# Start-up of the first feed-forward phase: order of the x-tile loads, first weight pair and raw-weight prefetch

A Trainium2 kernel in Tile, reviewed for correctness before it was run.

## The reference

~~~python
import math
import jax
import jax.numpy as jnp
from jax import lax
import numpy as np
D_MODEL = 1024
BATCH = 1
SEQ = 1024
DEPTH = 1
PLE_DIM = 256
D_FF = 2816
SSM_GROUP_CH = 16
SSM_GROUPS = 32
D_SSM = SSM_GROUPS * SSM_GROUP_CH
SSM_STATE = 64
GMLP_HEADS = 8
GMLP_HEAD_DIM = 64
D_GMLP = GMLP_HEADS * GMLP_HEAD_DIM
CHUNK = 128
D_IN = D_SSM + 2 * D_GMLP + 2 * D_MODEL
LN_EPS = 1e-5
DEEPNORM_ALPHA = (2.0 * DEPTH) ** 0.25
DEEPNORM_BETA = (8.0 * DEPTH) ** -0.25
kernel_name = "hybrid_s5_gmlp_macaron_deepnorm"
def _layer_norm(x, g, b):
    xf = x.astype(jnp.float32)
    mu = jnp.mean(xf, axis=-1, keepdims=True)
    var = jnp.mean(jnp.square(xf - mu), axis=-1, keepdims=True)
    y = (xf - mu) * lax.rsqrt(var + LN_EPS) * g.astype(jnp.float32) + b.astype(jnp.float32)
    return y.astype(x.dtype)
def _swiglu(x, w_in, w_out):
    h = x @ w_in
    gate, up = jnp.split(h, 2, axis=-1)
    return (jax.nn.silu(gate) * up) @ w_out
def _complex_affine_combine(e1, e2):
    a1r, a1i, b1r, b1i = e1
    a2r, a2i, b2r, b2i = e2
    ar = a2r * a1r - a2i * a1i
    ai = a2r * a1i + a2i * a1r
    br = a2r * b1r - a2i * b1i + b2r
    bi = a2r * b1i + a2i * b1r + b2i
    return (ar, ai, br, bi)
def _s5_branch(u, lam_re, lam_im, log_dt, b_re, b_im, c_re, c_im, d_skip, glu_w, glu_b):
    bsz, seq, _ = u.shape
    f32 = jnp.float32
    ug = u.reshape(bsz, seq, SSM_GROUPS, SSM_GROUP_CH).astype(f32)
    dt = jnp.exp(log_dt.astype(f32))[:, None]
    lre = lam_re.astype(f32)
    lim = lam_im.astype(f32)
    mag = jnp.exp(lre * dt)
    ab_re = mag * jnp.cos(lim * dt)
    ab_im = mag * jnp.sin(lim * dt)
    nr = ab_re - 1.0
    ni = ab_im
    den = lre * lre + lim * lim
    coef_re = ((nr * lre + ni * lim) / den)[..., None]
    coef_im = ((ni * lre - nr * lim) / den)[..., None]
    bre = b_re.astype(f32)
    bim = b_im.astype(f32)
    bb_re = coef_re * bre - coef_im * bim
    bb_im = coef_re * bim + coef_im * bre
    bu_re = jnp.einsum('blgi,gpi->blgp', ug, bb_re)
    bu_im = jnp.einsum('blgi,gpi->blgp', ug, bb_im)
    a_re = jnp.broadcast_to(ab_re, bu_re.shape)
    a_im = jnp.broadcast_to(ab_im, bu_im.shape)
    _, _, h_re, h_im = lax.associative_scan(
        _complex_affine_combine, (a_re, a_im, bu_re, bu_im), axis=1)
    y = (jnp.einsum('gip,blgp->blgi', c_re.astype(f32), h_re)
         - jnp.einsum('gip,blgp->blgi', c_im.astype(f32), h_im))
    y = y.reshape(bsz, seq, D_SSM).astype(u.dtype) + d_skip * u
    y = jax.nn.gelu(y)
    return y * jax.nn.sigmoid(y @ glu_w + glu_b)
def _gmlp_branch(z_u, z_v, ln_g, ln_b, w_s, b_s):
    bsz, seq, _ = z_v.shape
    n_chunks = seq // CHUNK
    u = jax.nn.gelu(z_u)
    v = _layer_norm(jax.nn.gelu(z_v), ln_g, ln_b)
    vh = v.reshape(bsz, n_chunks, CHUNK, GMLP_HEADS, GMLP_HEAD_DIM)
    causal = jnp.tril(jnp.ones((CHUNK, CHUNK), dtype=bool))
    ws = jnp.where(causal[None], w_s, 0.0)
    s = jnp.einsum('hts,bcshd->bcthd', ws, vh) + b_s.T[:, :, None]
    return u * s.reshape(bsz, seq, D_GMLP)
def setup_inputs(seed: int = 0) -> dict:
    key = jax.random.key(seed)
    ks = jax.random.split(key, 40)
    f32 = jnp.float32
    def nrm(k, shape, scale):
        return jax.random.normal(k, shape, f32) * scale
    def gain(k, shape):
        return 1.0 + 0.02 * jax.random.normal(k, shape, f32)
    def bias(k, shape):
        return 0.02 * jax.random.normal(k, shape, f32)
    L = DEPTH
    x = jax.random.normal(ks[0], (BATCH, SEQ, D_MODEL), f32)
    p = jax.random.normal(ks[1], (DEPTH, BATCH, SEQ, PLE_DIM), f32)
    ffn1_w_in = nrm(ks[2], (L, D_MODEL, 2 * D_FF), D_MODEL ** -0.5)
    ffn1_w_out = nrm(ks[3], (L, D_FF, D_MODEL), D_FF ** -0.5 * DEEPNORM_BETA)
    ln1_g = gain(ks[4], (L, D_MODEL))
    ln1_b = bias(ks[5], (L, D_MODEL))
    mix_w_in = nrm(ks[6], (L, D_MODEL, D_IN), D_MODEL ** -0.5)
    n_idx = jnp.arange(SSM_STATE, dtype=f32)
    ssm_lambda_re = -0.5 + 0.01 * jax.random.normal(ks[7], (L, SSM_GROUPS, SSM_STATE), f32)
    ssm_lambda_im = (math.pi * n_idx)[None, None, :] + 0.01 * jax.random.normal(
        ks[8], (L, SSM_GROUPS, SSM_STATE), f32)
    ssm_log_dt = jax.random.uniform(ks[9], (L, SSM_GROUPS), f32,
                                    minval=math.log(1e-3), maxval=math.log(1e-1))
    b_scale = (2.0 * SSM_GROUP_CH) ** -0.5
    c_scale = (2.0 * SSM_STATE) ** -0.5
    ssm_b_re = nrm(ks[10], (L, SSM_GROUPS, SSM_STATE, SSM_GROUP_CH), b_scale)
    ssm_b_im = nrm(ks[11], (L, SSM_GROUPS, SSM_STATE, SSM_GROUP_CH), b_scale)
    ssm_c_re = nrm(ks[12], (L, SSM_GROUPS, SSM_GROUP_CH, SSM_STATE), c_scale)
    ssm_c_im = nrm(ks[13], (L, SSM_GROUPS, SSM_GROUP_CH, SSM_STATE), c_scale)
    ssm_d = nrm(ks[14], (L, D_SSM), 1.0)
    ssm_glu_w = nrm(ks[15], (L, D_SSM, D_SSM), D_SSM ** -0.5)
    ssm_glu_b = bias(ks[16], (L, D_SSM))
    gmlp_ln_g = gain(ks[17], (L, D_GMLP))
    gmlp_ln_b = bias(ks[18], (L, D_GMLP))
    gmlp_w_s = nrm(ks[19], (L, GMLP_HEADS, CHUNK, CHUNK), CHUNK ** -0.5)
    gmlp_b_s = 1.0 + 0.02 * jax.random.normal(ks[20], (L, GMLP_HEADS, CHUNK), f32)
    up_a = nrm(ks[21], (L, D_SSM, D_MODEL), D_SSM ** -0.5)
    up_b = nrm(ks[22], (L, D_GMLP, D_MODEL), D_GMLP ** -0.5)
    mix_w_out = nrm(ks[23], (L, D_MODEL, D_MODEL), D_MODEL ** -0.5 * DEEPNORM_BETA)
    ln2_g = gain(ks[24], (L, D_MODEL))
    ln2_b = bias(ks[25], (L, D_MODEL))
    ffn2_w_in = nrm(ks[26], (L, D_MODEL, 2 * D_FF), D_MODEL ** -0.5)
    ffn2_w_out = nrm(ks[27], (L, D_FF, D_MODEL), D_FF ** -0.5 * DEEPNORM_BETA)
    ln3_g = gain(ks[28], (L, D_MODEL))
    ln3_b = bias(ks[29], (L, D_MODEL))
    ple_w_proj = nrm(ks[30], (L, PLE_DIM, D_MODEL), PLE_DIM ** -0.5 * DEEPNORM_BETA)
    ple_w_gate = nrm(ks[31], (L, D_MODEL, D_MODEL), D_MODEL ** -0.5)
    return {
        "x": x, "p": p,
        "ffn1_w_in": ffn1_w_in, "ffn1_w_out": ffn1_w_out, "ln1_g": ln1_g, "ln1_b": ln1_b,
        "mix_w_in": mix_w_in,
        "ssm_lambda_re": ssm_lambda_re, "ssm_lambda_im": ssm_lambda_im, "ssm_log_dt": ssm_log_dt,
        "ssm_b_re": ssm_b_re, "ssm_b_im": ssm_b_im, "ssm_c_re": ssm_c_re, "ssm_c_im": ssm_c_im,
        "ssm_d": ssm_d, "ssm_glu_w": ssm_glu_w, "ssm_glu_b": ssm_glu_b,
        "gmlp_ln_g": gmlp_ln_g, "gmlp_ln_b": gmlp_ln_b, "gmlp_w_s": gmlp_w_s, "gmlp_b_s": gmlp_b_s,
        "up_a": up_a, "up_b": up_b, "mix_w_out": mix_w_out, "ln2_g": ln2_g, "ln2_b": ln2_b,
        "ffn2_w_in": ffn2_w_in, "ffn2_w_out": ffn2_w_out, "ln3_g": ln3_g, "ln3_b": ln3_b,
        "ple_w_proj": ple_w_proj, "ple_w_gate": ple_w_gate,
    }
def reference(x, p, ffn1_w_in, ffn1_w_out, ln1_g, ln1_b, mix_w_in,
              ssm_lambda_re, ssm_lambda_im, ssm_log_dt, ssm_b_re, ssm_b_im, ssm_c_re, ssm_c_im,
              ssm_d, ssm_glu_w, ssm_glu_b, gmlp_ln_g, gmlp_ln_b, gmlp_w_s, gmlp_b_s,
              up_a, up_b, mix_w_out, ln2_g, ln2_b, ffn2_w_in, ffn2_w_out, ln3_g, ln3_b,
              ple_w_proj, ple_w_gate):
    splits = [D_SSM, D_SSM + D_GMLP, D_SSM + 2 * D_GMLP, D_SSM + 2 * D_GMLP + D_MODEL]
    for i in range(DEPTH):
        x = _layer_norm(DEEPNORM_ALPHA * x + 0.5 * _swiglu(x, ffn1_w_in[i], ffn1_w_out[i]),
                        ln1_g[i], ln1_b[i])
        proj = x @ mix_w_in[i]
        z_a, z_u, z_v, g_a, g_b = jnp.split(proj, splits, axis=-1)
        y_a = _s5_branch(z_a, ssm_lambda_re[i], ssm_lambda_im[i], ssm_log_dt[i],
                         ssm_b_re[i], ssm_b_im[i], ssm_c_re[i], ssm_c_im[i],
                         ssm_d[i], ssm_glu_w[i], ssm_glu_b[i]) @ up_a[i]
        y_b = _gmlp_branch(z_u, z_v, gmlp_ln_g[i], gmlp_ln_b[i],
                           gmlp_w_s[i], gmlp_b_s[i]) @ up_b[i]
        mixed = (jax.nn.sigmoid(g_a) * y_a + jax.nn.sigmoid(g_b) * y_b) @ mix_w_out[i]
        x = _layer_norm(DEEPNORM_ALPHA * x + mixed, ln2_g[i], ln2_b[i])
        x = _layer_norm(DEEPNORM_ALPHA * x + 0.5 * _swiglu(x, ffn2_w_in[i], ffn2_w_out[i]),
                        ln3_g[i], ln3_b[i])
        x = x + jax.nn.sigmoid(x @ ple_w_gate[i]) * (p[i] @ ple_w_proj[i])
    return x
_first_inputs = setup_inputs
def setup_inputs(seed=0):
    import zlib
    import numpy as np
    out = dict(_first_inputs(seed))
    spreads = {}
    factors = {'ln1_g': 2.918,
     'ln1_b': 2.743,
     'ssm_lambda_re': 64.0,
     'ssm_lambda_im': 64.0,
     'ssm_log_dt': 64.0,
     'ssm_b_re': 64.0,
     'ssm_b_im': 64.0,
     'ssm_c_re': 64.0,
     'ssm_c_im': 64.0,
     'ssm_glu_b': 64.0,
     'gmlp_ln_g': 43.29,
     'gmlp_ln_b': 42.954,
     'gmlp_b_s': 29.825,
     'ln2_g': 2.948,
     'ln2_b': 2.892,
     'ln3_g': 7.847,
     'ln3_b': 8.399}
    for name, (base, spread) in spreads.items():
        noise = np.random.default_rng([zlib.crc32(name.encode()), seed]).standard_normal(out[name].shape)
        drawn = base * np.exp(spread * noise) if base else spread * noise
        out[name] = jnp.asarray(drawn.astype(out[name].dtype))
    for name, factor in factors.items():
        out[name] = (out[name] * factor).astype(out[name].dtype)
    return out
_narrow_inputs = setup_inputs
def setup_inputs(seed=0):
    out = dict(_narrow_inputs(seed))
    wider = {'ssm_d': 4.64,
     'ssm_glu_w': 8.25,
     'ssm_glu_b': 12.0,
     'gmlp_ln_g': 4.52,
     'gmlp_ln_b': 4.51,
     'gmlp_b_s': 4.28,
     'up_a': 3.88,
     'ln3_g': 3.08,
     'ln3_b': 3.08}
    for name, times in wider.items():
        mean = out[name].mean()
        out[name] = (mean + times * (out[name] - mean)).astype(out[name].dtype)
    return out
_drawn_inputs = setup_inputs
def setup_inputs(seed=0):
    import zlib
    import numpy as np
    out = dict(_drawn_inputs(seed))
    spreads = {}
    factors = {}
    for name, (base, spread) in spreads.items():
        noise = np.random.default_rng([zlib.crc32(name.encode()), seed]).standard_normal(out[name].shape)
        drawn = base * np.exp(spread * noise) if base else spread * noise
        out[name] = jnp.asarray(drawn.astype(out[name].dtype))
    for name, factor in factors.items():
        out[name] = (out[name] * factor).astype(out[name].dtype)
    return out
~~~

## The kernel before

This version deadlocked:

~~~text
DeadlockException: Deadlock detected!
Tile wr3_260 (needed by I-261, InstDMACopy from kernel.py::135) is waiting for a slot of tag 'raw' of pool 'wraw' (bufs=3); all of that tag's slots are held by wr0_120, wr1_122, wr2_258.
Tile xt_x0_1_B22_292 (needed by I-293, InstMatmult from kernel.py::447) is waiting for a slot of tag 'tr' of pool 'pst' (bufs=2); all of that tag's slots are held by xt_x0_1_B11_270, xt_x0_1_B21_281.
Tile wls0_245 (needed by I-247, InstTensorTensor from kernel.py::61) is waiting for a slot of tag 'lo' of pool 'wsp' (bufs=5); all of that tag's slots are held by wla0_239, xs1_124, xs3_132, xs5_126, xs7_134.
If the tiles on a line above must be live at the same time, raise bufs= for their tag or give some of them another tag.
  line 1073, in kernel: with _tile.TileContext(nc) as tc, tc.manual_schedule(engines={nc.tensor.engine}):
~~~

Parts that the change does not touch are left out, as marked.

~~~python
import math
from contextlib import ExitStack
import concourse.bass as bass
import concourse.tile as tile
from concourse import mybir
from concourse.masks import make_identity
from concourse._compat import with_exitstack
F32 = mybir.dt.float32
F32R = mybir.dt.float32r
I32 = mybir.dt.int32
AF = mybir.ActivationFunctionType
ALU = mybir.AluOpType
PSUM = bass.MemoryType.PSUM
DRAM = bass.MemoryType.DRAM
P = 128
T = 1024
D = 1024
NT = T // P
KD = D // P
FF = 2816
NF = FF // P
HT = T // 2
HK = KD // 2
NG = 32
CH = 16
NS = 64
QS = 8
NCK = T // QS
DS = NG * CH
HEADS = 8
HD = 64
CHUNK = 128
EPS = 1e-5
ALPHA = 2.0 ** 0.25
WBUFS = 5
RAWBUFS = 3
AHEAD = 3
XC = ("B11", "B21", "B22", "T1", "T2", "T3", "T4")
SWEEPS = ((0, 1, 2), (3, 4, 5), (6, 7))
PSWEEPS = ((0, 4, 1), (5, 2, 6), (3, 7))
LN_US = 13.0
MAGIC = 12582912.0
@with_exitstack
def hybrid_layer(ctx, tc, t, out):
    nc = tc.nc
    DVE, ACT, POOL, PE = nc.vector, nc.scalar, nc.gpsimd, nc.tensor
    def pool(name, bufs=1, side="left", **kw):
        return tc.tile_pool(name=name, bufs=bufs, side=side, **kw)
# ... lines 49 to 51 left out
    ps = ctx.enter_context(tc.tile_pool(name="ps", bufs=6, space=PSUM))
    pst = ctx.enter_context(tc.tile_pool(name="pst", bufs=2, space=PSUM))
    dram = ctx.enter_context(tc.tile_pool(name="dram", bufs=1, space=DRAM))
    def bank(name):
        return ps.tile([P, 512], F32, name=name, tag="mm")
    def tbank(name):
        return pst.tile([P, 512], F32, name=name, tag="tr")
# ... lines 59 to 65 left out
    def run_due(due):
        i = 0
        while i < len(put_off):
            if due(put_off[i]):
                put_off.pop(i)[2]()
                i = 0
            else:
                i += 1
    def tick():
        run_due(lambda e: e[0] <= pe_us[0])
    def need_all():
        run_due(lambda e: True)
    def need(*keys):
        run_due(lambda e: e[1] in keys)
    jobs, job_at = [], {}
    made = {}
    def add_job(key, kind, raws):
        job_at[key] = len(jobs)
        jobs.append((key, kind, raws))
    def add_unit(key, pieces):
        add_job(key, "unit", [pieces])
    def cols(w, c0, n):
        return w[:, c0:c0 + n].rearrange("(k p) c -> p k c", p=P)
    w1i, w1o = t["ffn1_w_in"][0], t["ffn1_w_out"][0]
    w2i, w2o = t["ffn2_w_in"][0], t["ffn2_w_out"][0]
    wm, wmo = t["mix_w_in"][0], t["mix_w_out"][0]
    upa, upb = t["up_a"][0], t["up_b"][0]
    wpg, wpp = t["ple_w_gate"][0], t["ple_w_proj"][0]
    def ffn_jobs(nm, w_in, w_out, sweeps):
        for f in range(NF):
            add_job((nm, "h", f), "pair", [[(0, 1024, cols(w_in, f * P, P))], [(0, 1024, cols(w_in, FF + f * P, P))]])
        out_jobs(nm, w_out, NF, sweeps)
    def out_jobs(nm, w_out, n, sweeps):
        for si in range(len(sweeps)):
            for f in range(n):
                add_job((nm, "o", si, f), "out", [[(0, 1024, w_out[f * P:(f + 1) * P, :])]])
    ffn_jobs("f1", w1i, w1o, SWEEPS)
    for nm, c0 in (("zv", 2 * DS), ("za", 0), ("zu", DS)):
        for q in range(4):
            add_unit((nm, q), [(0, 1024, wm[q * 256:(q + 1) * 256, c0:c0 + 512].rearrange("(k p) c -> p k c", p=P))])
    for m in range(KD):
        for nm, c0 in (("ga", 3 * DS), ("gb", 3 * DS + D)):
            add_unit((nm, m), [(0, 1024, cols(wm, c0 + m * P, P))])
    for q in range(2):
        add_unit(("gl", q), [(0, 1024, t["ssm_glu_w"][0][q * 256:(q + 1) * 256, :].rearrange("(k p) c -> p k c", p=P))])
    for m in range(KD):
        add_unit(("up", m), [(0, 512, cols(upa, m * P, P)), (512, 512, cols(upb, m * P, P))])
    out_jobs("mo", wmo, KD, PSWEEPS)
    ffn_jobs("f2", w2i, w2o, SWEEPS)
    for dh in range(2):
        for q in range(4):
            add_unit(("pg", dh, q), [(0, 1024, wpg[q * 256:(q + 1) * 256, dh * 512:(dh + 1) * 512]
                                      .rearrange("(k p) c -> p k c", p=P))])
        add_unit(("pp", dh), [(0, 1024, wpp[:, dh * 512:(dh + 1) * 512].rearrange("(k p) c -> p k c", p=P))])
    loads = [(ji, pieces) for ji, (_, _, raws) in enumerate(jobs) for pieces in raws]
    first_load = {}
    for li, (ji, _) in enumerate(loads):
        first_load.setdefault(ji, li)
    loaded, g_loaded = [], {}
    phase = {}
    def load_raws(upto):
        while len(loaded) <= min(upto, len(loads) - 1):
            i = len(loaded)
            ji, pieces = loads[i]
            raw = wraw_p.tile([P, 1024], F32, name=f"wr{i}", tag="raw")
            for o, n, src in pieces:
                dst = raw[:, o:o + n]
                if len(src.shape) == 3:
                    dst = dst.rearrange("p (k c) -> p k c", c=src.shape[2])
                nc.sync.dma_start(out=dst, in_=src)
            loaded.append(raw)
    def load_g(ji):
        key, kind, _ = jobs[ji]
        if kind == "out" and ji not in g_loaded and key[0] in phase:
            nm, _, si, f = key
            tts = phase[nm]["sweeps"][si]
            g = phase[nm]["graw"].tile([P, 3 * P], F32, name=f"gr_{nm}_{si}_{f}", tag="graw")
            i = 0
            while i < len(tts):
                n = 1
                while i + n < len(tts) and tts[i + n] == tts[i] + n:
                    n += 1
                nc.sync.dma_start(out=g[:, i * P:(i + n) * P], in_=phase[nm]["g_d"][f, :, tts[i] * P:(tts[i] + n) * P])
                i += n
            g_loaded[ji] = g
    n_made = [0]
    def make_jobs(upto):
        while n_made[0] <= min(upto, len(jobs) - 1):
            i = n_made[0]
            key, kind, raws = jobs[i]
            if kind == "pair" and "pair" not in phase or kind == "out" and key[0] not in phase:
                return
            li = first_load[i]
            load_raws(li + len(raws) - 1)
            if kind == "pair":
                made[key] = make_pair(i, loaded[li], loaded[li + 1])
            else:
                hi = wsp_p.tile([P, 1024], F32R, name=f"wh{i}", tag="hi")
                lo = wsp_p.tile([P, 1024], F32R, name=f"wl{i}", tag="lo")
                split(hi, lo, loaded[li])
                made[key] = (hi, lo)
                if kind == "out":
                    load_g(i)
                    g, ph = g_loaded.pop(i), phase[key[0]]
                    gh = ph["ghl"].tile([P, 3 * P], F32R, name=f"gh{i}", tag="gh")
                    gl = ph["ghl"].tile([P, 3 * P], F32R, name=f"gl{i}", tag="gl")
                    n = len(ph["sweeps"][key[2]]) * P
                    split(gh[:, :n], gl[:, :n], g[:, :n])
                    made[key] += (gh, gl)
            n_made[0] += 1
            upto_l = li + len(raws) - 1 + RAWBUFS
            while len(loaded) <= min(upto_l, len(loads) - 1):
                load_raws(len(loaded))
                load_g(loads[len(loaded) - 1][0])
    def make_pair(i, rg, ru):
        sp_, sm = phase["pair"]
        s12 = sp_.tile([P, 1024], F32, name=f"s12_{i}", tag="s")
        s34 = sp_.tile([P, 1024], F32, name=f"s34_{i}", tag="s")
        a11, a12, a21, a22 = rg[:, :512], rg[:, 512:], ru[:, :512], ru[:, 512:]
        s1, s2, s3, s4 = s12[:, :512], s12[:, 512:], s34[:, :512], s34[:, 512:]
        big = lambda nm: (wsp_p.tile([P, 1024], F32R, name=f"wh{nm}{i}", tag="hi"),
                          wsp_p.tile([P, 1024], F32R, name=f"wl{nm}{i}", tag="lo"))
        b1 = big("a")
        split(*b1, rg)
        DVE.tensor_tensor(out=s1, in0=a21, in1=a22, op=ALU.add)
        DVE.tensor_tensor(out=s2, in0=s1, in1=a11, op=ALU.subtract)
        b2 = big("s")
        split(*b2, s12)
        DVE.tensor_tensor(out=s3, in0=a11, in1=a21, op=ALU.subtract)
        DVE.tensor_tensor(out=s4, in0=a12, in1=s2, op=ALU.subtract)
        b3 = big("t")
        split(*b3, s34)
        b4 = (sm.tile([P, 512], F32R, name=f"wh4_{i}", tag="h4"), sm.tile([P, 512], F32R, name=f"wl4_{i}", tag="l4"))
        split(*b4, a22)
        v = lambda a, o: a[:, o:o + 512].rearrange("p (k c) -> p k c", c=P)
        two = lambda b, o: (v(b[0], o), v(b[1], o))
        return {"A11": two(b1, 0), "A12": two(b1, 512), "S1": two(b2, 0), "S2": two(b2, 512),
                "S3": two(b3, 0), "S4": two(b3, 512), "A22": two(b4, 0)}
    def take(key, ahead):
        make_jobs(job_at[key] + ahead)
        return made.pop(key)
    def unit(key, inner):
        hi, lo = take(key, AHEAD)
        v = lambda a: a.rearrange("p (k c) -> p k c", c=inner)
        return v(hi), v(lo)
    ident = const.tile([P, P], F32, name="ident")
    make_identity(nc, ident)
    def load_ln(p, g, b, n, nm):
        gt = p.tile([P, n], F32, name=f"lng_{nm}", tag="lng")
        bt = p.tile([P, n], F32, name=f"lnb_{nm}", tag="lnb")
        gbT = p.tile([P, 2, n // P], F32, name=f"lnT_{nm}", tag="lnT")
        for i, (w, v) in enumerate(((gt, g), (bt, b))):
            nc.gpsimd.dma_start(out=w, in_=v[0].partition_broadcast(P))
            if n == D:
                nc.gpsimd.dma_start(out=gbT[:, i, :], in_=v[0].rearrange("(k p) -> p k", p=P),
                                    allow_slow_non_contiguous=True)
        return gt, bt, gbT
    small = ctx.enter_context(pool("small", 3))
    def normalize(y, n, nm):
        nst = n // 512
        st = small.tile([P, 2, 6], F32, name=f"st_{nm}", tag="st")
        for i in range(nst):
            DVE.bn_stats(out=st[:, i, :], in_=y[:, i * 512:(i + 1) * 512])
        mv = small.tile([P, 2], F32, name=f"mv_{nm}", tag="mv")
        DVE.bn_aggr(out=mv, in_=st[:, :nst, :].rearrange("p a b -> p (a b)"))
        r = small.tile([P, 4], F32, name=f"rs_{nm}", tag="rs")
        h, rv, w = r[:, 0:1], r[:, 1:2], r[:, 2:3]
        DVE.tensor_scalar(out=h, in0=mv[:, 1:2], scalar1=EPS, scalar2=0.5, op0=ALU.add, op1=ALU.mult)
        DVE.tensor_scalar(out=rv.bitcast(I32), in0=h.bitcast(I32), scalar1=-0.5,
                          scalar2=float(0x5F3759DF - (1 << 22) - (1 << 31)), op0=ALU.mult, op1=ALU.add)
        for _ in range(3):
            DVE.scalar_tensor_tensor(out=w, in0=rv, scalar=h, in1=rv, op0=ALU.mult, op1=ALU.mult)
            DVE.scalar_tensor_tensor(out=rv, in0=w, scalar=-1.5, in1=rv, op0=ALU.add, op1=ALU.mult)
        DVE.tensor_scalar(out=y, in0=y, scalar1=mv[:, 0:1], scalar2=rv, op0=ALU.subtract, op1=ALU.mult)
    def to_T(src, xh, xl, tt, nm, tmp=None, gbT=None, qs=(0, 1)):
        for q in qs:
            tb = tbank(f"xt_{nm}_{tt}_{q}")
            for i in range(4):
                k = 4 * q + i
                PE.transpose(tb[:, i * P:(i + 1) * P], src[:, k * P:(k + 1) * P], ident)
            if gbT is not None:
                xf = tmp.tile([P, 512], F32, name=f"xf_{nm}_{tt}_{q}", tag="sg")
                for i in range(4):
                    k = 4 * q + i
                    ACT.activation(out=xf[:, i * P:(i + 1) * P], in_=tb[:, i * P:(i + 1) * P], func=AF.Identity,
                                   scale=gbT[:, 0, k:k + 1], bias=gbT[:, 1, k:k + 1])
                tb = xf
            split(xh[:, 4 * q:4 * q + 4, tt * P:(tt + 1) * P], xl[:, 4 * q:4 * q + 4, tt * P:(tt + 1) * P],
                  tb.rearrange("p (k c) -> p k c", c=P))
    halves = {}
    def to_blocks(src, xc, tt, nm, tmp, gbT=None, qs=(0, 1)):
        j, h = tt % 4, tt // 4
        for q in qs:
# ... lines 259 to 262 left out
            if q == 0:
                halves[nm, tt] = tmp.tile([P, 1024], F32, name=f"xr_{nm}_{tt}", tag="s")
# ... lines 265 to 301 left out
    def keep_busy(n):
        idle = bank("idle")
        for _ in range(n):
            PE.matmul(idle[:, 0:P], lhsT=ident, rhs=ident, start=True, stop=True)
    def mm3(acc, a, b, start, stop):
        (ah, al), (bh, bl) = a, b
        PE.matmul(acc, lhsT=ah, rhs=bh, start=start, stop=False)
        PE.matmul(acc, lhsT=ah, rhs=bl, start=False, stop=False)
        PE.matmul(acc, lhsT=al, rhs=bh, start=False, stop=stop)
        pe_us[0] += 3 * 0.216 * bh.shape[-1] / 512
    def three(acc, terms):
        n = len(terms)
        for i, (a, b) in enumerate(terms):
            tick()
# ... lines 316 to 318 left out
    def snake(accs, n, lhs, rhs, done):
# ... lines 320 to 323 left out
        for q in order:
            for i, acc in enumerate(accs):
# ... lines 326 to 328 left out
                if q == order[-1]:
                    done(i, acc)
    snaked = [False]
    def prod(acc, cs, a, b, start, stop):
        for k in range(HK):
            tick()
            (ah, al), (bh, bl) = (x[:, k, :] for x in a), (x[:, k, cs] for x in b)
            for i, (p, q) in enumerate(((ah, bh), (ah, bl), (al, bh))):
                PE.matmul(acc[:, cs], lhsT=p, rhs=q, start=start and k == 0 and i == 0, stop=stop and k == HK - 1 and i == 2,
                          skip_group_check=True)
            pe_us[0] += 3 * 0.233 * bh.shape[-1] / 512
    def hidden(nm, xc, g_d, ep, cut):
        for f, cs in [(0, slice(0, cut)), (0, slice(cut, HT))] + [(f, slice(0, HT)) for f in range(1, NF)]:
            if cs.start == 0:
                w, es = take((nm, "h", f), 0), [ep.tile([P, HT], F32, name=f"e{b}_{nm}_{f}", tag=f"e{b}",
                                                        bufs=2 if b < 2 else 1) for b in range(4)]
            b1, b2, b3 = (bank(f"p{b}_{nm}_{f}_{cs.start}") for b in range(3))
            if cs.stop == HT:
                make_jobs(job_at[nm, "h", f] + 1)
            s1, s2, s3, s5 = (e[:, cs] for e in es)
            need(*[("x", 4 * h + j) for j in range(cs.start // P, cs.stop // P) for h in range(2)])
            p = lambda acc, a, b, start, stop: prod(acc, cs, w[a], xc[b], start, stop)
            p(b1, "A11", "B11", True, False)
            ACT.copy(out=s1, in_=b1[:, cs])
            p(b3, "S1", "T1", True, False)
            ACT.copy(out=s5, in_=b3[:, cs])
            p(b1, "S2", "T2", False, False)
            ACT.copy(out=s2, in_=b1[:, cs])
            p(b2, "A12", "B21", True, True)
            DVE.tensor_tensor(out=s1, in0=s1, in1=b2[:, cs], op=ALU.add)
            ACT.activation(out=s1, in_=s1, func=AF.Silu)
            p(b1, "S3", "T3", False, False)
            ACT.copy(out=s3, in_=b1[:, cs])
            p(b3, "S4", "B22", False, True)
            DVE.tensor_tensor(out=s2, in0=s2, in1=b3[:, cs], op=ALU.add)
            ACT.activation(out=s2, in_=s2, func=AF.Silu)
            DVE.tensor_tensor(out=s3, in0=s3, in1=s5, op=ALU.add)
            p(b1, "A22", "T4", False, True)
            DVE.scalar_tensor_tensor(out=s1, in0=s1, scalar=0.5, in1=b1[:, cs], op0=ALU.mult, op1=ALU.mult)
            DVE.scalar_tensor_tensor(out=s2, in0=s2, scalar=0.5, in1=s3, op0=ALU.mult, op1=ALU.mult)
# ... lines 369 to 374 left out
    def out_phase(nm, n, y_of, after, hook=None):
        sweeps = phase[nm]["sweeps"]
        for si, tts in enumerate(sweeps):
            po = {(tt, dh): bank(f"po_{nm}_{tt}_{dh}") for tt in tts for dh in range(2)}
            ops = {}
            tail = 2
            def products(f, i, tt):
                wh, wl, gh, gl = ops[f]
                c = slice(i * P, (i + 1) * P)
                for dh in range(2):
                    ds_ = slice(dh * 512, (dh + 1) * 512)
                    mm3(po[tt, dh], (gh[:, c], gl[:, c]), (wh[:, ds_], wl[:, ds_]), f == 0, f == n - 1)
            ys = {}
            for f in range(n - tail):
                ops[f] = take((nm, "o", si, f), AHEAD)
                for i, tt in enumerate(tts):
                    tick()
                    products(f, i, tt)
                if f == (n - tail) // 2:
                    for tt in tts:
                        ys[tt] = y_of(tt)
                if hook is not None:
                    hook(si, f)
            for f in range(n - tail, n):
                ops[f] = take((nm, "o", si, f), AHEAD)
            if si == len(sweeps) - 1:
                make_jobs(job_at[nm, "o", si, n - 1] + 1)
            for i, tt in enumerate(tts):
                for f in range(n - tail, n):
                    tick()
                    products(f, i, tt)
                y = ys[tt]
                for dh in range(2):
                    ds_ = slice(dh * 512, (dh + 1) * 512)
                    DVE.scalar_tensor_tensor(out=y[:, ds_], in0=y[:, ds_], scalar=ALPHA, in1=po[tt, dh],
                                             op0=ALU.mult, op1=ALU.add)
                after(tt, y)
    def pair_pools(es, nm):
        phase["pair"] = es.enter_context(pool(f"sp_{nm}", 3)), es.enter_context(pool(f"sm_{nm}", 1))
        es.callback(phase.pop, "pair")
        return phase["pair"][0]
    def blocks_of(p, nm):
        return {x: [p.tile([P, HK, HT], F32R, name=f"{x}{hl}_{nm}") for hl in "hl"] for x in XC}
    par = {"glu_b": const.tile([P, 4], F32, name="glu_b")}
    x_v = t["x"][0].rearrange("(n p) d -> n p d", p=P)
    g1_d = dram.tile([NF, P, T], F32, name="g1_d")
    g2_d = dram.tile([NF, P, T], F32, name="g2_d")
    mix_d = dram.tile([KD, P, T], F32, name="mix_d")
    x1_d = dram.tile([NT, P, D], F32, name="x1_d")
    x2_d = dram.tile([NT, P, D], F32, name="x2_d")
    with pool("xc1", side="right") as xc_p, ExitStack() as hs:
        xc = blocks_of(xc_p, "1")
        xtmp = pair_pools(hs, "f1")
        ep = hs.enter_context(pool("ev1", 2))
        xs = {}
        def load_x(tt):
            xs[tt] = wsp_p.tile([P, D], F32, name=f"xs{tt}", tag="lo" if tt % 2 else "hi")
            nc.sync.dma_start(out=xs[tt], in_=x_v[tt])
        def x_blocks(j, eng):
            xa, xb = xs.pop(j), xs.pop(j + 4)
            lo, hi = slice(0, 512), slice(512, 1024)
            t13, t24 = (xtmp.tile([P, 1024], F32, name=f"xd{i}_{j}", tag="s") for i in range(2))
            for o, p, q in ((t13[:, lo], xb[:, lo], xa[:, lo]),
                            (t24[:, lo], xb[:, hi], t13[:, lo]),
                            (t13[:, hi], xb[:, hi], xb[:, lo]),
                            (t24[:, hi], xa[:, hi], t24[:, lo])):
                eng.tensor_tensor(out=o, in0=p, in1=q, op=ALU.subtract)
            return [("B11", xa[:, lo]), ("B21", xa[:, hi]), ("B22", xb[:, hi]), ("T1", t13[:, lo]), ("T2", t24[:, lo]),
                    ("T3", t13[:, hi]), ("T4", t24[:, hi])]
        def x_T(j, name, src):
            tb = tbank(f"xt_x0_{j}_{name}")
            for i in range(4):
                PE.transpose(tb[:, i * P:(i + 1) * P], src[:, i * P:(i + 1) * P], ident)
            cs = slice(j * P, (j + 1) * P)
            split(xc[name][0][:, :, cs], xc[name][1][:, :, cs], tb.rearrange("p (k c) -> p k c", c=P))
        with tc.manual_schedule(engines={nc.sync.engine, nc.scalar.engine, nc.vector.engine}):
            for tt in (0, 4):
                load_x(tt)
            load_raws(1)
            for tt in (1, 5, 2, 6, 3, 7):
                load_x(tt)
            warm = const.tile([P, 1], F32, name="warm")
            ACT.activation(out=warm, in_=ident[:, 0:1], func=AF.Silu)
            keep_busy(14)
            blocks = {0: x_blocks(0, DVE)}
            for b in blocks[0]:
                x_T(0, *b)
                keep_busy(3)
            make_jobs(0)
            blocks[1] = x_blocks(1, DVE)
            for b in blocks[1]:
                x_T(1, *b)
                keep_busy(3)
        for j in (2, 3):
            blocks[j] = x_blocks(j, POOL)
            for i, b in enumerate(blocks[j]):
                defer(1.0 + 4.5 * (j - 2) + 0.6 * i, ("x", j), lambda j=j, b=b: x_T(j, *b))
        hidden("f1", xc, g1_d, ep, 256)
    xt_stack = ExitStack()
    par_p = xt_stack.enter_context(pool("par", side="right"))
    xt_p = xt_stack.enter_context(pool("xt1", side="right"))
    xh = xt_p.tile([P, KD, T], F32R, name="xh")
    xl = xt_p.tile([P, KD, T], F32R, name="xl")
    def store(x_d):
        return lambda tt: lambda y: nc.gpsimd.dma_start(out=x_d[tt], in_=y)
    def norms(nm, gb, transposed, keep):
        return lambda tt, y: norm_tile(y, tt, nm, gb, transposed, keep(tt))
    y_stack, out_stack = ExitStack(), ExitStack()
    out_pools(out_stack, "f1", SWEEPS, g1_d, 5)
    yp = y_stack.enter_context(pool("y1", 3, side="right"))
    tmp = y_stack.enter_context(pool("t1", 2, side="right"))
    gb = load_ln(y_stack.enter_context(pool("ln1", side="right")), t["ln1_g"], t["ln1_b"], D, "1")
    prm = ssm_params(nc, par_p, pool, t, ident, tbank, par, lambda: tc.manual_schedule(engines={POOL.engine}))
    def after1(tt, y):
        def keep():
            POOL.tensor_tensor(out=y, in0=y, in1=gb[0], op=ALU.mult)
            POOL.tensor_tensor(out=y, in0=y, in1=gb[1], op=ALU.add)
            nc.gpsimd.dma_start(out=x1_d[tt], in_=y)
        norm_tile(y, tt, "x1", lambda qs: to_T(y, xh, xl, tt, "x1", tmp, gb[2], qs), keep, 6.0 * (tt % 3 + 1) if tt < 6 else 0)
    def y_load(p, nm, src):
        def load(tt):
            y = p.tile([P, D], F32, name=f"y_{nm}_{tt}", tag="y")
            nc.gpsimd.dma_start(out=y, in_=src(tt))
            return y
        return load
    out_phase("f1", NF, y_load(yp, "1", lambda tt: x_v[tt]), after1,
              lambda si, f: next(prm, None) if f >= 2 else None)
    out_stack.close()
    sig_d = dram.tile([KD, 2, P, 2, 512], F32, name="sig_d")
    slots_stack = ExitStack()
    z1 = slots_stack.enter_context(pool("z1"))
    def z_block(nm, lhs, evac):
        us = [unit((nm, q), 512) for q in range(4)]
        for half in range(2):
            need(*[("x", 4 * half + i) for i in range(4)])
            accs = [bank(f"p{nm}_{4 * half + i}") for i in range(4)]
            snake(accs, KD, lambda i, k: (lhs(xh, k, 4 * half + i), lhs(xl, k, 4 * half + i)),
                  lambda k: at(us[k // 2], slice(None), k % 2), lambda i, acc: evac(4 * half + i, acc))
    with ExitStack() as mx:
        nat = lambda a, k, tt: a[:, k, tt * P:(tt + 1) * P]
        strided = lambda a, k, s: a[:, k, :].rearrange("p (c s) -> p s c", s=QS)[:, s, :]
        v = z1.tile([P, NT, 512], F32, name="v", tag="z")
        last = {}
        def ev_v(tt, pz):
            ACT.activation(out=v[:, tt, :], in_=pz, func=AF.Gelu_apprx_tanh)
            normalize(v[:, tt, :], 512, f"v_{tt}")
            last["v"] = DVE.tensor_tensor(out=v[:, tt, :], in0=v[:, tt, :], in1=gbv[0], op=ALU.mult)
            last["p"] = POOL.tensor_tensor(out=v[:, tt, :], in0=v[:, tt, :], in1=gbv[1], op=ALU.add)
        with pool("lnv", side="right") as lnp:
            gbv = load_ln(lnp, t["gmlp_ln_g"], t["gmlp_ln_b"], 512, "v")
            z_block("zv", nat, ev_v)
        y_stack.close()
        z2 = slots_stack.enter_context(pool("z2"))
        mp = mx.enter_context(pool("mp"))
        sigp = mx.enter_context(pool("sigp", 2))
        wst = mp.tile([P, HEADS, CHUNK], F32, name="wst")
        bst = mp.tile([P, HEADS], F32, name="bst")
        nc.gpsimd.dma_start(out=bst, in_=t["gmlp_b_s"][0].rearrange("h t -> t h"), allow_slow_non_contiguous=True)
        wsn = wraw_p.tile([P, 1024], F32, name="wsn", tag="raw").rearrange("p (h s) -> p h s", s=CHUNK)
        nc.gpsimd.dma_start(out=wsn, in_=t["gmlp_w_s"][0].rearrange("h t s -> t h s"))
        POOL.affine_select(out=wsn, in_=wsn, pattern=[[0, HEADS], [-1, CHUNK]], compare_op=ALU.is_ge, fill=0.0,
                           base=0, channel_multiplier=1)
        def ws_T(q):
            tb = tbank(f"ws_{q}")
            for i in range(4):
                PE.transpose(tb[:, i * P:(i + 1) * P], wsn[:, 4 * q + i, :], ident)
            ACT.copy(out=wst[:, 4 * q:4 * q + 4, :], in_=tb.rearrange("p (h s) -> p h s", s=CHUNK))
        for q in range(2):
            defer(50.0, ("ws", q), lambda q=q: ws_T(q))
        za = z2.tile([P, NG, QS, CH], F32, name="za", tag="za")
# ... lines 545 to 547 left out
        xg = z2.tile([P, NG, NCK], F32, name="xg", tag="zb")
# ... lines 549 to 555 left out
        u = z2.tile([P, NT, 512], F32, name="u", tag="za")
        z_block("zu", nat, lambda tt, pz: ACT.activation(out=u[:, tt, :], in_=pz, func=AF.Gelu_apprx_tanh))
        need(("ws", 0), ("ws", 1))
        for h in range(HEADS):
            pb = bank(f"pb_{h}")
            pbv = pb.rearrange("p (c d) -> p c d", d=HD)
            uh = u[:, :, h * HD:(h + 1) * HD]
            PE.matmul(pbv, lhsT=wst[:, h, :], rhs=v[:, :, h * HD:(h + 1) * HD], start=True, stop=True)
            DVE.scalar_tensor_tensor(out=uh, in0=pbv, scalar=bst[:, h:h + 1], in1=uh, op0=ALU.add, op1=ALU.mult)
        y = z1.tile([P, QS, DS], F32, name="y", tag="z")
        def gate(m, gi, h):
# ... lines 567 to 573 left out
            sg = sigp.tile([P, 512], F32, name=f"sg_{nm}_{m}_{h}", tag="sig")
# ... lines 575 to 588 left out
        for i in range(4 * KD):
            if i % 3 == 0 and i // 3 <= n_slices:
# ... lines 591 to 594 left out
                if not more:
# ... lines 596 to 599 left out
                    yg["h"] = z2.tile([P, 4, T], F32R, name="ygh", tag="zb")
                    yg["l"] = glp.tile([P, 4, T], F32R, name="ygl")
# ... lines 602 to 608 left out
        ybh = yb_p.tile([P, 4, T], F32R, name="ybh")
        ybl = yb_p.tile([P, 4, T], F32R, name="ybl")
# ... lines 611 to 619 left out
        ya = z1.tile([P, 4, T], F32, name="ya", tag="z")
        for h in range(2):
            hs = slice(h * 512, (h + 1) * 512)
            for j in range(4):
# ... lines 624 to 627 left out
                sg = glp.tile([P, 512], F32, name=f"glu_{h}_{j}", tag=f"glu{j % 2}")
# ... lines 629 to 632 left out
    yah = ya_p.tile([P, 4, T], F32R, name="yah")
    yal = ya_p.tile([P, 4, T], F32R, name="yal")
# ... lines 635 to 643 left out
    with pool("t2", 2) as tmp:
        need(*[("yb", j) for j in range(8)])
        for m in range(KD):
            w = unit(("up", m), P)
            hh = [slice(h * 512, (h + 1) * 512) for h in range(2)]
            sg = [[tmp.tile([P, 512], F32, name=f"s{nm}_{m}_{h}", tag=tg) for nm, tg in (("ga", "sg"), ("gb", "gf"))]
# ... lines 650 to 665 left out
    gbT2 = const.tile([P, 2, KD], F32, name="lnT_2")
    for i, v in enumerate((t["ln2_g"], t["ln2_b"])):
        nc.gpsimd.dma_start(out=gbT2[:, i, :], in_=v[0].rearrange("(k p) -> p k", p=P), allow_slow_non_contiguous=True)
    def after2(tt, y):
        norm_tile(y, tt, "x2", lambda qs: to_blocks(y, xc, tt, "x2", sp_, gbT2, qs),
# ... lines 671 to 678 left out
    xa = ctx.enter_context(pool("xa3", side="right")).tile([P, NT, D], F32, name="xa3")
    xt_p = ctx.enter_context(pool("xt3", side="right"))
    xh = xt_p.tile([P, KD, T], F32R, name="xh3")
    xl = xt_p.tile([P, KD, T], F32R, name="xl3")
# ... lines 683 to 698 left out
    with pool("pl") as pp_, pool("plt", 5) as plt_p:
        pr = pp_.tile([P, NT, 256], F32, name="pr")
        nc.sync.dma_start(out=pr, in_=t["p"][0, 0].rearrange("(n p) d -> p n d", p=P))
        pth = pp_.tile([P, 2, T], F32R, name="pth")
        ptl = pp_.tile([P, 2, T], F32R, name="ptl")
# ... lines 704 to 711 left out
        for dh in range(2):
# ... lines 713 to 725 left out
            for t0 in range(0, NT, 2):
                def gated(i, acc):
                    sg = plt_p.tile([P, 512], F32, name=f"ple_{dh}_{t0 + i}", tag="sg")
# ... lines 729 to 736 left out
def ssm_params(nc, const, pool, t, ident, tbank, par, manual):
    DVE, ACT, POOL, PE = nc.vector, nc.scalar, nc.gpsimd, nc.tensor
    NP_ = NG // 2
    def keep(nm, shape):
        par[nm] = const.tile(shape, F32, name=f"par_{nm}")
        return par[nm]
    with pool("sprm") as sp:
        w = sp.tile([P, 40, NP_], F32, name="sprm_w")
# ... lines 745 to 766 left out
        with manual():
            lre, lim, ldt = new(), new(), new()
            nc.gpsimd.dma_start(out=lre, in_=t["ssm_lambda_re"][0].rearrange("(t a) p -> (a p) t", a=2),
                                allow_slow_non_contiguous=True)
            nc.gpsimd.dma_start(out=lim, in_=t["ssm_lambda_im"][0].rearrange("(t a) p -> (a p) t", a=2),
                                allow_slow_non_contiguous=True)
            ldt_v = t["ssm_log_dt"][0].rearrange("(t a) -> a t", a=2)
            for a in range(2):
                nc.gpsimd.dma_start(out=ldt[a * NS:(a + 1) * NS, :], in_=ldt_v[a].partition_broadcast(NS),
                                    allow_slow_non_contiguous=True)
            bl = sp.tile([P, 2, NP_, CH], F32, name="sprm_b")
            for i, nm in enumerate(("ssm_b_re", "ssm_b_im")):
                nc.gpsimd.dma_start(out=bl[:, i], in_=t[nm][0].rearrange("(t a) p i -> (a p) t i", a=2))
            cl = sp.tile([P, 2, 4, 2, NS], F32, name="sprm_c")
# ... lines 781 to 785 left out
            POOL.affine_select(out=dm, in_=dm, pattern=[[0, NG], [1, CH]], compare_op=ALU.is_equal, fill=0.0, base=0,
                               channel_multiplier=-1)
            nc.gpsimd.dma_start(out=par["glu_b"], in_=t["ssm_glu_b"][0].rearrange("(j p) -> p j", p=P), allow_slow_non_contiguous=True)
        yield
        def rint(a, o=None):
            return tsc(a, MAGIC, ALU.add, -MAGIC, ALU.add, o)
        def exp(x):
            keep_ = used[0]
            res = new()
            x = tsc(x, -170.0, ALU.max, 170.0, ALU.min)
            n = rint(tsc(x, 1.4426950408889634, ALU.mult))
            r = stt(n, -0.693359375, x, ALU.mult, ALU.add)
# ... lines 798 to 851 left out
        big = sp.tile([P, 2, NP_, CH], F32, name="sprm_big")
        n = 1
        while n < QS:
            shp = [P, NP_, n]
            x1, x2 = big[:, 0, :, 0:n], big[:, 1, :, 0:n]
# ... lines 857 to 928 left out
def ssm_slices(nc, sp, bank, tbank, par, ident, xg, y, defer, need):
    DVE, ACT, POOL, PE = nc.vector, nc.scalar, nc.gpsimd, nc.tensor
    SL = 2
    SG = 2 * SL
    pw, bb, ct, rot, m8, dm = (par[k] for k in ("pw", "bb", "ct", "rot", "mag8", "dm"))
    wt = sp.tile([P, SG, 2, NS], F32, name="ssm_wt")
    ca = sp.tile([P, SL, 2, QS, CH], F32, name="ssm_ca")
    cbd = sp.tile([P, 2, SL, 2, CH], F32, name="ssm_cbd")
    dmat = sp.tile([P, QS, SG * CH], F32, name="ssm_dmat")
    for z in (cbd, dmat):
        POOL.memset(z, 0.0)
    for sl in range(NG // SG):
        t0 = sl * SL
        tsl = slice(t0, t0 + SL)
        def tmp(nm, n=SL * P):
            return sp.tile([P, n], F32, name=f"ssm_{nm}_{sl}", tag=nm)
        def cmul(eng, or_, oi, ar, ai, br, bi, x1, x2, conj=False):
            eng.tensor_tensor(out=x1, in0=ar, in1=br, op=ALU.mult)
            eng.tensor_tensor(out=x2, in0=ai, in1=bi, op=ALU.mult)
# ... lines 948 to 956 left out
        qm = sp.tile([P, 2, SL * P], F32, name=f"ssm_q_{sl}", tag="q")
# ... lines 958 to 997 left out
        e = sp.tile([P, 2, SL * P], F32, name=f"ssm_e_{sl}", tag="e")
# ... lines 999 to 1011 left out
        def states(sl=sl, t0=t0, tmp=tmp, e=e, er=er, ei=ei, x1=x1, x2=x2):
            pb = bank(f"ssm_b_{sl}")
            for gl in range(SG):
                PE.matmul(pb[:, gl * P:(gl + 1) * P], lhsT=wt[:, gl].rearrange("p r n -> p (r n)"),
                          rhs=xg[:, sl * SG + gl, :], start=True, stop=True)
            bs = sp.tile([P, 2, SL * P], F32, name=f"ssm_bs_{sl}", tag="bs")
            pbv = pb.rearrange("p (t a c) -> p t a c", t=SL, a=2)
# ... lines 1019 to 1021 left out
            bm = sp.tile([P, 2, SL * P], F32, name=f"ssm_bm_{sl}", tag="bm")
            cmul(DVE, bm[:, 0, :], bm[:, 1, :], bs[:, 0, :], bs[:, 1, :], e[:, 0, :], e[:, 1, :], x1, x2, conj=True)
            gm = sp.tile([P, 2, SL * P], F32, name=f"ssm_gm_{sl}", tag="gm")
            for ri in range(2):
# ... lines 1026 to 1029 left out
            hm = sp.tile([P, SL, 2, P], F32, name=f"ssm_h_{sl}", tag="h")
# ... lines 1031 to 1041 left out
        def outputs(hm, sl=sl):
            py = bank(f"ssm_y_{sl}")
            for gl in range(SG):
                o = py[:, gl * P:(gl + 1) * P]
                PE.matmul(o, lhsT=hm[:, gl // 2, gl % 2, :], rhs=ca[:, gl // 2, gl % 2].rearrange("p s i -> p (s i)"),
                          start=True, stop=False)
                PE.matmul(o.rearrange("p (s i) -> p s i", i=CH), lhsT=xg[:, sl * SG + gl, :],
                          rhs=dmat[:, :, gl * CH:(gl + 1) * CH], start=False, stop=True)
            ACT.copy(out=y[:, :, sl * SG * CH:(sl + 1) * SG * CH].rearrange("p s (g i) -> p g s i", i=CH),
                     in_=py.rearrange("p (g s i) -> p g s i", s=QS, i=CH))
# ... lines 1052 to 1055 left out
_INS = ["x", "p", "ffn1_w_in", "ffn1_w_out", "ln1_g", "ln1_b", "mix_w_in", "ssm_lambda_re", "ssm_lambda_im",
# ... lines 1057 to 1059 left out
def kernel(**inputs):
# ... lines 1061 to 1064 left out
    from concourse.bass_utils import run_bass_kernel_spmd as _run
    nc = _bacc.Bacc("TRN2", target_bir_lowering=False, num_devices=1)
    arrays, aps = {}, {}
    for name in _INS:
        a = _np.ascontiguousarray(inputs[name])
        arrays[f"in_{name}_dram"] = a
        aps[name] = nc.dram_tensor(f"in_{name}_dram", a.shape, _mybir.dt.from_np(a.dtype), kind="ExternalInput").ap()
    out = nc.dram_tensor("out_0_dram", (1, T, D), F32, kind="ExternalOutput").ap()
# ... lines 1073 to 1077 left out
~~~

## The change

The x tiles borrow slots from the split-weight pool while the first Strassen-style weight pair is built in that same pool. The change loads only the six x tiles wanted first, builds the first weight pair without prefetching further raw weights, and then loads x tiles 3 and 7 and one more raw weight tile. A `loading` flag on `make_jobs` turns the prefetch loop off for that single call. In this way the six split tiles of the pair and the x tiles in flight fit the five slots of each tag.

~~~diff
--- before.py
+++ after.py
@@ -148,9 +148,9 @@
                 nc.sync.dma_start(out=g[:, i * P:(i + n) * P], in_=phase[nm]["g_d"][f, :, tts[i] * P:(tts[i] + n) * P])
                 i += n
             g_loaded[ji] = g
     n_made = [0]
-    def make_jobs(upto):
+    def make_jobs(upto, loading=True):
         while n_made[0] <= min(upto, len(jobs) - 1):
             i = n_made[0]
             key, kind, raws = jobs[i]
             if kind == "pair" and "pair" not in phase or kind == "out" and key[0] not in phase:
@@ -173,9 +173,9 @@
                     split(gh[:, :n], gl[:, :n], g[:, :n])
                     made[key] += (gh, gl)
             n_made[0] += 1
             upto_l = li + len(raws) - 1 + RAWBUFS
-            while len(loaded) <= min(upto_l, len(loads) - 1):
+            while loading and len(loaded) <= min(upto_l, len(loads) - 1):
                 load_raws(len(loaded))
                 load_g(loads[len(loaded) - 1][0])
     def make_pair(i, rg, ru):
         sp_, sm = phase["pair"]
@@ -450,18 +450,21 @@
         with tc.manual_schedule(engines={nc.sync.engine, nc.scalar.engine, nc.vector.engine}):
             for tt in (0, 4):
                 load_x(tt)
             load_raws(1)
-            for tt in (1, 5, 2, 6, 3, 7):
+            for tt in (1, 5, 2, 6):
                 load_x(tt)
             warm = const.tile([P, 1], F32, name="warm")
             ACT.activation(out=warm, in_=ident[:, 0:1], func=AF.Silu)
             keep_busy(14)
             blocks = {0: x_blocks(0, DVE)}
             for b in blocks[0]:
                 x_T(0, *b)
                 keep_busy(3)
-            make_jobs(0)
+            make_jobs(0, loading=False)
+            for tt in (3, 7):
+                load_x(tt)
+            load_raws(2)
             blocks[1] = x_blocks(1, DVE)
             for b in blocks[1]:
                 x_T(1, *b)
                 keep_busy(3)
~~~

## The check

The check is the build for the chip, then a run in the instruction-level simulator with its race detector on. The run must end, and the outputs must be finite and agree with the reference within bounds. The ways it can end:

A. it passes
B. a data race: two accesses to the same memory (SBUF, PSUM or DRAM) that nothing orders, a PSUM bank conflict among them
C. a semaphore race: a wait that different increments can meet, or an increment or clear that is not ordered with a wait and can change what the wait sees
D. deadlock or hang: instructions wait on each other for ever, whether the build finds the cycle, the simulator stops, or the run times out
E. NaN or inf turns up in an output or on the way
F. wrong values: finite, but they differ from the reference by more than the check allows
G. a read of memory that was never written or still holds another tile's data, or an access out of bounds
H. the build refuses the kernel: no space, an operand or instruction that the hardware rules do not allow, or a check of the builder such as low-precision accumulation
I. the chip stops the program with an error

## The review, before the run

The main risk is slots, since the inner block fixes the order of SP, ACT and DVE, and the outer one fixes PE. The reported cycle was on `lo`: xs1, xs5, xs3, xs7 and wla0 filled five slots. wls0 then waited on DVE ahead of the x_blocks(1) work that would have freed xs1.

**Tag `lo` (5).** First writes now come in the order xs1, xs5, wla0, wls0, wlt0, xs3, xs7. The pair brings the count to 2 + 3 = 5, so `make_jobs(0, loading=False)` needs no release. xs3 and xs7 wait on SP for xs1 and xs5. Those end with `x_blocks(1, DVE)` and the x_T(1) transposes. Neither needs an SP instruction queued after xs3, because xs1, xs5, wr0 and wr1 are all issued earlier. No cycle.

**Tag `hi` (5).** xs0, xs4, xs2 and xs6 take four slots and wha0 the fifth. whs0 and wht0 take the slots of xs0 and xs4, whose last readers are the x_T(0) transposes, earlier on PE. The result is 2 + 3 = 5.

**Tag `s` (3).** The order is xd0_0, xd1_0, s12_0, s34_0, xd0_1, xd1_1, then the POOL tiles.
- s34_0 and xd0_1 reuse the x_T(0) tiles, and xd1_1 reuses s12_0 or s34_0 after their splits. All of these come earlier in program order.
- xd0_2, xd1_2 and xd0_3 fill the three slots. xd1_3 waits for x_T(2), which PE runs before x_T(3).

**Tag `raw` (3).** wr0, wr1 and wr2 fit without a wait. In the second chunk of f = 0, `make_jobs(job_at[nm, "h", f] + 1)` calls `load_raws(3)` and finds three tiles loaded. It issues wr3 into a slot freed by pair 0. Prefetch then resumes to index 6. Load 2 belongs to a pair job, so the skipped `load_g` would have done nothing.

**Deferred transposes.** The first chunk advances `pe_us` by 28 × 0.3495 = 9.79 µs, and its last tick is at 9.44. The latest deferral is 1.0 + 4.5 + 3.6 = 9.1. All of x_T(2) and x_T(3) therefore precede chunk two, and xs2, xs6, xs3 and xs7 free slots for pair 1. wht1 may wait for whs0, which ends at the S2 product of chunk two and needs nothing from pair 1. ACT and DVE are no longer held to program order there.

**PSUM.** `tr` has two banks, and each is released by the ACT and DVE halves of a split that precede later work. `mm` has six banks. The two chunks of f = 0 use three each, and the idle banks have no readers. Reading b1 and b3 between accumulations is tracked as a dependency. The Trainium skill's PSUM page allows a synchronised read in the middle of a group. `start` is set once per chain.

**Python state.** `xs` holds 3 and 7 before `x_blocks(3, POOL)` pops them. `n_made` is 1 after the first call, so `take((nm, "h", f), 0)` at f = 0 builds nothing twice. `first_load` indexing is unaffected.

**Values.** The loads move in time only. T1 to T4, S1 to S4 and the sums in `hidden` give C11, C12, C21 and C22. T4 is negated and its product added, which is consistent. No read of unwritten data appears: every x tile is loaded whole before its subtraction or transpose.

**Races.** All changed accesses are tile accesses with generated waits. The reuse of xs1 and xs5 by xs3 and xs7 is ordered by the release, which waits for all accessors.

**Least trust.** The earlier build stopped near the start, so it says nothing about later slots. The weakest place is the hand-over from `out_phase("mo", ...)` to the second hidden phase. There `take(..., AHEAD)` can reach pair jobs while the transposed blocks share tag `s` with three slots. If the pair pools are already registered in `phase`, pairs built early could crowd that tag. The lines that decide this are not shown, and the change does not touch them.

Chances: A 74, B 3, C 1, D 14, E 1, F 3, G 1, H 2, I 1.

Forecast: A.

## The result

The version deadlocked.

~~~text
DeadlockException: Deadlock detected!
Tile wh4_151_10917 (needed by I-10919, InstTensorCopy from kernel.py::60) is waiting for a slot of tag 'h4' of pool 'sm_f2' (bufs=1); all of that tag's slots are held by wh4_150_10857.
Tile wht151_10913 (needed by I-10915, InstTensorCopy from kernel.py::60) is waiting for a slot of tag 'hi' of pool 'wsp' (bufs=5); all of that tag's slots are held by wha150_10841, wha151_10901, whs150_10847, whs151_10907, wht150_10853.
Tile wr178_10923 (needed by I-10924, InstDMACopy from kernel.py::135) is waiting for a slot of tag 'raw' of pool 'wraw' (bufs=3); all of that tag's slots are held by wr175_10861, wr176_10863, wr177_10921.
Tile xr_x2_3_11116 (needed by I-11117, InstActivation from kernel.py::271) is waiting for a slot of tag 's' of pool 'sp_f2' (bufs=3); all of that tag's slots are held by s12_152_10925, s34_151_10900, s34_152_10926.
Tile xt_x2_7_0_11153 (needed by I-11154, InstMatmult from kernel.py::262) is waiting for a slot of tag 'tr' of pool 'pst' (bufs=2); all of that tag's slots are held by xt_x2_3_0_11111, xt_x2_3_1_11138.
If the tiles on a line above must be live at the same time, raise bufs= for their tag or give some of them another tag.
  line 1076, in kernel: with _tile.TileContext(nc) as tc, tc.manual_schedule(engines={nc.tensor.engine}):
~~~

## The repair

A later version passed the same check. Against the failing version:

~~~diff
--- before.py
+++ after.py
@@ -337,22 +337,22 @@
                 PE.matmul(acc[:, cs], lhsT=p, rhs=q, start=start and k == 0 and i == 0, stop=stop and k == HK - 1 and i == 2,
                           skip_group_check=True)
             pe_us[0] += 3 * 0.233 * bh.shape[-1] / 512
     def hidden(nm, xc, g_d, ep, cut):
         for f, cs in [(0, slice(0, cut)), (0, slice(cut, HT))] + [(f, slice(0, HT)) for f in range(1, NF)]:
             if cs.start == 0:
                 w, es = take((nm, "h", f), 0), [ep.tile([P, HT], F32, name=f"e{b}_{nm}_{f}", tag=f"e{b}",
                                                         bufs=2 if b < 2 else 1) for b in range(4)]
             b1, b2, b3 = (bank(f"p{b}_{nm}_{f}_{cs.start}") for b in range(3))
+            s1, s2, s3, s5 = (e[:, cs] for e in es)
+            need(*[("x", 4 * h + j) for j in range(cs.start // P, cs.stop // P) for h in range(2)])
             if cs.stop == HT:
                 make_jobs(job_at[nm, "h", f] + 1)
-            s1, s2, s3, s5 = (e[:, cs] for e in es)
-            need(*[("x", 4 * h + j) for j in range(cs.start // P, cs.stop // P) for h in range(2)])
             p = lambda acc, a, b, start, stop: prod(acc, cs, w[a], xc[b], start, stop)
             p(b1, "A11", "B11", True, False)
             ACT.copy(out=s1, in_=b1[:, cs])
             p(b3, "S1", "T1", True, False)
             ACT.copy(out=s5, in_=b3[:, cs])
             p(b1, "S2", "T2", False, False)
             ACT.copy(out=s2, in_=b1[:, cs])
             p(b2, "A12", "B21", True, True)
             DVE.tensor_tensor(out=s1, in0=s1, in1=b2[:, cs], op=ALU.add)
@@ -368,41 +368,45 @@
             DVE.scalar_tensor_tensor(out=s2, in0=s2, scalar=0.5, in1=s3, op0=ALU.mult, op1=ALU.mult)
             if cs.stop == HT:
                 for h in range(2):
                     nc.gpsimd.dma_start(out=g_d[f, :, h * HT:(h + 1) * HT], in_=es[h])
     def out_pools(es, nm, sweeps, g_d, bufs=3):
         phase[nm] = dict(sweeps=sweeps, g_d=g_d, graw=es.enter_context(pool(f"graw_{nm}", 3)),
                          ghl=es.enter_context(pool(f"ghl_{nm}", bufs)))
     def out_phase(nm, n, y_of, after, hook=None):
         sweeps = phase[nm]["sweeps"]
+        last = job_at[nm, "o", len(sweeps) - 1, n - 1]
+        def operands(si, f):
+            i = job_at[nm, "o", si, f]
+            return take((nm, "o", si, f), min(AHEAD, max(last - i, 0)))
         for si, tts in enumerate(sweeps):
             po = {(tt, dh): bank(f"po_{nm}_{tt}_{dh}") for tt in tts for dh in range(2)}
             ops = {}
             tail = 2
             def products(f, i, tt):
                 wh, wl, gh, gl = ops[f]
                 c = slice(i * P, (i + 1) * P)
                 for dh in range(2):
                     ds_ = slice(dh * 512, (dh + 1) * 512)
                     mm3(po[tt, dh], (gh[:, c], gl[:, c]), (wh[:, ds_], wl[:, ds_]), f == 0, f == n - 1)
             ys = {}
             for f in range(n - tail):
-                ops[f] = take((nm, "o", si, f), AHEAD)
+                ops[f] = operands(si, f)
                 for i, tt in enumerate(tts):
                     tick()
                     products(f, i, tt)
                 if f == (n - tail) // 2:
                     for tt in tts:
                         ys[tt] = y_of(tt)
                 if hook is not None:
                     hook(si, f)
             for f in range(n - tail, n):
-                ops[f] = take((nm, "o", si, f), AHEAD)
+                ops[f] = operands(si, f)
             if si == len(sweeps) - 1:
                 make_jobs(job_at[nm, "o", si, n - 1] + 1)
             for i, tt in enumerate(tts):
                 for f in range(n - tail, n):
                     tick()
                     products(f, i, tt)
                 y = ys[tt]
                 for dh in range(2):
                     ds_ = slice(dh * 512, (dh + 1) * 512)
~~~

## Which parts matter

Each of these was run through the same check:

- only the part of the repair at lines 346 to 349 (from `if cs.stop == HT:`) of the failing version: deadlocked, as before
- only the part of the repair at lines 377 to 377 (from `for si, tts in enumerate(sweeps):`) of the failing version: deadlocked, as before
- the repair without its part at lines 346 to 349 (from `if cs.stop == HT:`) of the failing version: passed the check
- the repair without its part at lines 389 to 389 (from `ops[f] = take((nm, "o", si, f), AHEAD)`) of the failing version: passed the check
- the repair without its part at lines 399 to 399 (from `ops[f] = take((nm, "o", si, f), AHEAD)`) of the failing version: deadlocked, as before

## Why

The start-up cycle is gone. No tile of the first message appears in the new one. The second deadlock lies in code whose behaviour the change leaves as it was, at the hand-over from the `mo` output phase to the second feed-forward. The earlier build stopped before reporting on that place.

**Which jobs are involved.** Counting `add_job` calls:
- `f1` has 22 pair jobs (0–21) and 66 output jobs (22–87).
- The units are 12 + 16 + 2 + 8 (88–125).
- `mo` has 24 output jobs (126–149).
- The pairs of `f2` start at 150.

In the last `mo` sweep, f = 6 is job 148 and f = 7 is job 149. The tail loop runs `ops[f] = take((nm, "o", si, f), AHEAD)` with AHEAD = 3, so it calls `make_jobs(151)` and then `make_jobs(152)`. The pool `sm_f2` in the message, and pair 152's tiles numbered below `xt_x2_3_0`, show that `phase["pair"]` was already set, so the early return in `make_jobs` did not stop it. Pairs 150, 151 and 152 are therefore built before the last sweep's `after(tt, y)` calls for tiles 3 and 7.

**Slots.** One pair needs three `hi`, three `lo`, one `h4`, one `l4` and two `s` tiles. `hi` has 5 slots, `h4` has 1 and `s` has 3.
- Pair 150 takes three `hi` slots and pair 151 takes two. wht151 then waits, and wh4_151 waits for wh4_150.
- Pair 150's tiles are last read in the second chunk of f = 0 in `hidden`, because both chunks use the same `w`.
- s34_151 stays held because its split needs wht151. The subtractions and additions of pair 152 run ahead of their blocked splits, so s12_152 and s34_152 take the other two `s` slots.

**The cycle.** Later in code order, xr_x2_3 needs an `s` slot and finds three holders created before it. Without xr_x2_3, the banks xt_x2_3_0 and xt_x2_3_1 are not emptied, and these are both `tr` slots. xt_x2_7_0, next in code order, waits for one of them.

PE keeps program order under `manual_schedule(engines={nc.tensor.engine})`. The second chunk's products need tile 7's blocks first, through `need`. Those products are what would free pair 150's `hi` tiles for wht151, which closes the loop.

wr178 is a consequence. Counting loads, wr175 is the second raw tile of pair 151, whose `a22` split waits on wh4_151. wr176 and wr177 belong to pair 152, and wr178 is a prefetch for pair 153.

**The repair.** `operands` caps the look-ahead at `last - i`. That is 1 for f = 6 and 0 for f = 7, so both stop at job 149. Only pair 150 is built before the sweep's end, by the existing `make_jobs(job_at[nm, "o", si, n - 1] + 1)`. This removes the cause.

The runs of parts bear this out:
- The repair without its change at line 399 deadlocks, so the tail call decides.
- The definition at line 377 alone does nothing, since no line uses it.
- Line 389 is not needed. Its furthest reach in the last sweep is f = 5, job 147, and 147 + 3 = 150, which is built anyway.
- Moving `need` ahead of `make_jobs` in `hidden` (lines 346–349) is neither sufficient nor required.

**Not settled.** Two of the three `s` holders are pair 152's, which suggests that pair 152 is the decisive excess. Capping the look-ahead at 151 was not run. `norm_tile` and the value of `cut` for `f2` are left out, so the exact moment when tile 3's transposes are issued is inferred from the message.

## On a chip

The build stops, so no program reaches the chip. The cycle is a real one by the code, since PE order and slot reuse wait on each other, so such a program would hang rather than give wrong numbers. That rests on the code and the tool message; nothing was run on a chip.

## The review in hindsight

The review named the right place under "Least trust": "There `take(..., AHEAD)` can reach pair jobs while the transposed blocks share tag `s` with three slots." It then left the point open with "The lines that decide this are not shown, and the change does not touch them," gave D 14, and forecast A. That an edit leaves a place alone says nothing about its safety when the earlier build never got past it, as the review itself had noted.

The review did not do the count there that it did for the start. The printed job list gives 148 + 3 = 151 and 149 + 3 = 152. `make_pair` gives three `hi` per pair against `WBUFS = 5`, and `pool(f"sm_{nm}", 1)` gives one `h4`. Two early pairs already exceed both, so the second waits for the first, whose last products come after tile 7's blocks. The excess alone is not the fault, since `hidden` also builds one pair ahead.

The setting of `phase["pair"]` for `f2` is indeed left out. Even so, `after2` passes `sp_` to `to_blocks` in a visible line, and `to_blocks` allocates tag `s` from it. That made it likely that the pair pools existed before `out_phase("mo", ...)` ran. The start-up finding of no cycle held up: the new message contains none of those tiles.

## What to carry to other kernels

When a change clears one slot deadlock, count the slots again at every later phase boundary, because the earlier build gave no evidence about anything behind the first cycle. A constant look-ahead that crosses into a phase whose jobs need more slots per job should be counted in that phase's units: here three jobs ahead meant nine `hi` tiles against five slots. Check whether scratch of jobs built early shares a tag with work that must run before those jobs can be consumed.
